# A change to a kernel

A Trainium2 kernel in Tile for eight cores. Each change is traced through the code before it is run; then its result is given, and at the end why.

## The inputs

From the reference program:

~~~python
D_MODEL = 1024
BATCH = 1
SEQ = 256
DEPTH = 2
D_MIX = D_MODEL
SB_WIDTH = D_MIX // 2
CONV_WIDTH = D_MIX - SB_WIDTH
SB_HEAD_DIM = 64
SB_HEADS = SB_WIDTH // SB_HEAD_DIM
CONV_K = 3
Q_BLOCK = 128
D_FF = 7 * D_MODEL // 2
N_EXPERTS = 8
TOP_K = 2
D_PLE = 256
N_DENSE = (DEPTH + 1) // 2
N_MOE = DEPTH // 2
D_IN_PROJ = 3 * SB_WIDTH + 3 * CONV_WIDTH
EPS = 1e-6
kernel_name = "hybrid_stickbreak_shortconv_moe_ple"
_drawn_inputs = setup_float32
def setup_float32(seed: int = 0) -> dict:
    key = jax.random.key(0)
    ks = jax.random.split(key, 24)
    def nrm(k, shape, scale):
        return jax.random.normal(k, shape, jnp.float32) * scale
    def gain(k, shape):
        return 1.0 + 0.02 * jax.random.normal(k, shape, jnp.float32)
    return {
        "x": nrm(ks[0], (BATCH, SEQ, D_MODEL), 1.0),
        "p": nrm(ks[1], (DEPTH, BATCH, SEQ, D_PLE), 1.0),
        "mix_norm_g": gain(ks[2], (DEPTH, D_MODEL)),
        "w_in": nrm(ks[3], (DEPTH, D_MODEL, D_IN_PROJ), D_MODEL ** -0.5),
        "q_norm_g": gain(ks[4], (DEPTH, SB_HEAD_DIM)),
        "k_norm_g": gain(ks[5], (DEPTH, SB_HEAD_DIM)),
        "conv_w": nrm(ks[6], (DEPTH, CONV_K, CONV_WIDTH), CONV_K ** -0.5),
        "conv_b": nrm(ks[7], (DEPTH, CONV_WIDTH), 0.02),
        "attn_out_g": gain(ks[8], (DEPTH, SB_WIDTH)),
        "conv_out_g": gain(ks[9], (DEPTH, CONV_WIDTH)),
        "w_o": nrm(ks[10], (DEPTH, D_MIX, D_MODEL), D_MIX ** -0.5),
        "ffn_norm_g": gain(ks[11], (DEPTH, D_MODEL)),
        "dense_w1": nrm(ks[12], (N_DENSE, D_MODEL, D_FF), D_MODEL ** -0.5),
        "dense_w3": nrm(ks[13], (N_DENSE, D_MODEL, D_FF), D_MODEL ** -0.5),
        "dense_w2": nrm(ks[14], (N_DENSE, D_FF, D_MODEL), D_FF ** -0.5),
        "router_w": nrm(ks[15], (N_MOE, D_MODEL, N_EXPERTS), D_MODEL ** -0.5),
        "moe_w1": nrm(ks[16], (N_MOE, N_EXPERTS, D_MODEL, D_FF), D_MODEL ** -0.5),
        "moe_w3": nrm(ks[17], (N_MOE, N_EXPERTS, D_MODEL, D_FF), D_MODEL ** -0.5),
        "moe_w2": nrm(ks[18], (N_MOE, N_EXPERTS, D_FF, D_MODEL), D_FF ** -0.5),
        "ple_norm_g": gain(ks[19], (DEPTH, D_MODEL)),
        "ple_gate_w": nrm(ks[20], (DEPTH, D_MODEL, D_MODEL), D_MODEL ** -0.5),
        "ple_proj_w": nrm(ks[21], (DEPTH, D_PLE, D_MODEL), D_PLE ** -0.5),
    }
def setup_float32(seed=0):
    import zlib
    import numpy as np
    out = dict(_drawn_inputs(seed))
    spreads = {}
    factors = {'q_norm_g': 3.925,
     'k_norm_g': 7.594,
     'attn_out_g': 2.98,
     'conv_out_g': 2.71,
     'ple_norm_g': 29.512,
     'ffn_norm_g': 3.111}
    for name, (base, spread) in spreads.items():
        noise = np.random.default_rng([zlib.crc32(name.encode()), seed]).standard_normal(out[name].shape)
        drawn = base * np.exp(spread * noise) if base else spread * noise
        out[name] = __import__('jax').numpy.asarray(drawn.astype(out[name].dtype))
    for name, factor in factors.items():
        out[name] = (out[name] * factor).astype(out[name].dtype)
    return out
def setup_inputs():
    return {k: jnp.asarray(v).astype(jnp.bfloat16) for k, v in setup_float32(0).items()}
~~~

## The kernel

This version passes the check below. Parts that the changes do not touch are left out, as marked.

~~~python
from concourse import mybir
import concourse.bass as bass
AX = ("core_a", "core_b", "hbm")
BF = mybir.dt.bfloat16
F16 = mybir.dt.float16
F32 = mybir.dt.float32
F32R = mybir.dt.float32r
U32 = mybir.dt.uint32
I32 = mybir.dt.int32
AF = mybir.ActivationFunctionType
ALU = mybir.AluOpType
EPS = 1e-6
# ... lines 13 to 30 left out
def kernel(tc, ins, outs):
    nc = tc.nc
    V, S, T, P = nc.vector, nc.scalar, nc.tensor, nc.gpsimd
    from contextlib import ExitStack
    with ExitStack() as es:
        cst = es.enter_context(tc.sbuf_pool(name="cst", bufs=1))
        tmp = es.enter_context(tc.sbuf_pool(name="tmp", bufs=1))
        ring = es.enter_context(tc.sbuf_pool(name="ring", bufs=NR))
        early_es = ExitStack()
        early = early_es.enter_context(tc.sbuf_pool(name="early", bufs=1))
        psp = es.enter_context(tc.psum_pool(name="psp", bufs=2))
        def pA(shape=(128, 512), dt=F32):
            return psp.tile(list(shape), dt, name="pA")
        def pB(shape=(128, 512), dt=F32):
            return psp.tile(list(shape), dt, name="pB")
        def pS(shape=(128, 512), dt=F32):
            return psp.tile(list(shape), dt, name="pS")
# ... lines 48 to 51 left out
        def table(name, after=()):
            t = S.preload_act_table_set(name)
            for a in after:
                tc.add_manual_dep(t.ins, a.ins.name, NOSYNC, reason="table")
            es.enter_context(tc.issue_after(t.ins))
        ET = mybir.EngineType
        es.enter_context(tc.manual_schedule(engines={ET.PE, ET.Activation, ET.DVE}))
        table("natural_log_exp_and_others")
        mxd = cst.tile([128, 2, 8, 128], F16, name="mxd")
        h1d = cst.tile([128, 2, 8, 128], F16, name="h1d")
# ... lines 62 to 75 stand in the diff
        def exchange(dst, src, **kw):
            s = cc.sems[semi[0]]
            semi[0] += 1
            inc = cc.remote_dma_broadcast_einops(dst, src, remote_sem=s, **kw)
            cc.wait_inc(s, inc, acquire=[dst])
        def allgather(dst, src):
            exchange(dst, src, repeat="R p f -> S p R f")
        def alltoall(dst, src):
            exchange(dst, src, rearrange="R p S f -> S p R f")
        pend = []
        mark_t = cst.tile([128, 1], F32, name="mark_t")
        def window(n):
            if not n:
                return
            trig = cc.last_trigger
            m = P.memset(mark_t[:], 0.0)
            tc.add_manual_dep(m.ins, trig.ins.name, NOSYNC, reason="window")
            for _ in range(n):
                if pend:
                    i = pend.pop(0)()
                    tc.add_manual_dep(i.ins, m.ins.name, SYNC, reason="window")
# ... lines 97 to 102 stand in the diff
        D2 = P.dma_start
        L(out=xt[:, 0, :], in_=xr[:, 0, :])
        L(out=xt[:, 1, :], in_=xr[:, 1, :])
        pid_sp = nc.sync.partition_id()
        nc.scalar.dma_start(out=G[0:16, :], in_=ins["mix_norm_g"].rearrange("l (j p) -> (l j) p", p=128))
        win = [early.tile([128, 8, 6, 64], BF, name=f"win{l}") for l in range(2)]
        def win_loads(l):
            v = ins["w_in"][l].rearrange("(j p) (s n) -> p j s n", p=128, s=6)
            return [
                (lambda slot=slot, seg=seg: L(out=win[l][:, :, slot, :], in_=v[:, :, seg, bass.ds(pid_sp * 64, 64)]))
                for slot, seg in ((0, 0), (1, 3), (2, 1), (3, 4), (4, 2), (5, 5))
            ]
        for f in win_loads(0):
            f()
        xo = early.tile([128, 2, 128], BF, name="xo")
        L(out=xo[:], in_=xr[:, :, bass.ds(pid_sp * 128, 128)])
        D2(out=G[64:66, 0:64], in_=ins["q_norm_g"][:, :])
        D2(out=G[66:68, 0:64], in_=ins["k_norm_g"][:, :])
        D2(out=G[64:70, 64:128], in_=ins["conv_w"].rearrange("l i c -> (l i) c"))
# ... lines 122 to 129 stand in the diff
            return [
                lambda: L(out=wo[l][0:64], in_=ins["w_o"][l, 0:512].rearrange("(r p) n -> p r n", p=64)),
                lambda: L(out=wo[l][64:128], in_=ins["w_o"][l, 512:1024].rearrange("(r p) n -> p r n", p=64)),
            ]
        def gw_loads(l):
            return [lambda: L(out=gw[l][:], in_=ins["ple_gate_w"][l].rearrange("(j p) n -> p j n", p=128))]
        for f in wo_loads(0):
            f()
        dw1 = ring.tile([128, 4096], BF, name="wk")
        dw3 = ring.tile([128, 4096], BF, name="wk")
        dw2 = ring.tile([128, 4096], BF, name="wk")
        w1v = dw1[:, 0:3584].rearrange("p (j f) -> p j f", j=8)
        w3v = dw3[:, 0:3584].rearrange("p (j f) -> p j f", j=8)
        w2v = dw2[0:112].rearrange("p (k n) -> p k n", k=4)
        for t, nm in ((w1v, "dense_w1"), (w3v, "dense_w3")):
            v = ins[nm][0].rearrange("(j p) f -> p j f", p=128)
# ... lines 146 to 165 stand in the diff
        def moe_load(nm, g, hh):
            def go():
                if hh == 0:
                    k = len(mw)
                    mw[nm, g] = (late2[0] if NR <= k < NR + NL else ring).tile([128, 4096], BF, name="wk")
                t = mw[nm, g]
                if nm == "moe_w2":
                    o = t[:].rearrange("p (k n) -> p k n", k=4)[:, hh * 2 : hh * 2 + 2]
                    i = ins[nm][0, 0, g * 512 : g * 512 + 512].rearrange("(k p) n -> p k n", p=128)[:, hh * 2 : hh * 2 + 2]
                else:
                    o = t[:].rearrange("p (j f) -> p j f", j=8)[:, hh * 4 : hh * 4 + 4]
                    i = ins[nm][0, 0].rearrange("(j p) f -> p j f", p=128)[:, hh * 4 : hh * 4 + 4, g * 512 : g * 512 + 512]
                return L(out=o, in_=i)
# ... lines 179 to 182 left out
        idb = cst.tile([128, 128], BF, name="idb")
        V.tensor_scalar(out=idb[:], in0=d[:], scalar1=0.0, scalar2=None, op0=ALU.is_equal)
        onb = cst.tile([128, 128], BF, name="onb")
        V.memset(onb[:], 1.0)
        epsc = cst.tile([128, 1], F32, name="epsc")
        V.memset(epsc[:], EPS)
        on32 = cst.tile([128, 64], F32, name="on32")
# ... lines 190 to 192 left out
        GT = cst.tile([128, 72], F32, name="GT")
        warm0 = pW((128, 128))
        for _ in range(14):
            T.matmul(warm0[:], onb[:], onb[:], start=True, stop=True)
        xT = early.tile([128, 2, 8, 128], F16, name="xT")
        sqx = tmp.tile([128, 2, 8, 128], BF, name="sq")
        for b in range(2):
            for h in range(2):
                hs = slice(h * 4, h * 4 + 4)
# ... lines 202 to 210 left out
        for _ in range(8):
            T.matmul(warm0[:], onb[:], onb[:], start=True, stop=True)
        idh = cst.tile([128, 128], F16, name="idh")
# ... lines 214 to 218 left out
        ngm = cst.tile([128, 2, 128], BF, name="ngm")
        P.memset(ngm[:, 0], 0.0)
        P.tensor_scalar(out=ngm[:, 1], in0=d[:], scalar1=0.0, scalar2=-1e30, op0=ALU.is_le, op1=ALU.mult)
        tris = cst.tile([128, 128], BF, name="tris")
        P.tensor_scalar(out=tris[:], in0=d[:], scalar1=0.0, scalar2=None, op0=ALU.is_gt)
        ng32 = cst.tile([128, 128], F32, name="ng32")
        P.memset(ng32[:], -1.0)
        obd = cst.tile([128, 128], BF, name="obd")
        P.memset(obd[:], 0.0)
        P.memset(obd[0:64, 0:64], 1.0)
        P.memset(obd[64:128, 64:128], 1.0)
        mhalf = cst.tile([128, 2], F32, name="mhalf")
        P.memset(mhalf[:], -0.5)
        io8 = cst.tile([128, 8], F32, name="io8")
# ... lines 233 to 245 stand in the diff
                V.tensor_scalar(out=t3[:, j].bitcast(F16), in0=t3[:, j], scalar1=GT[:, col + j : col + j + 1], scalar2=None, op0=ALU.mult)
        def scale_win(l, js):
            for j in js:
                w = win[l][:, j].rearrange("p s n -> p (s n)")
                V.tensor_scalar(out=w.bitcast(F16), in0=w, scalar1=GT[:, l * 8 + j : l * 8 + j + 1], scalar2=None, op0=ALU.mult)
        def squares(src, b):
            sq = sqt[0]
            V.tensor_tensor(out=sq[:, b, 0:3], in0=src[:, b, 0:3], in1=src[:, b, 0:3], op=ALU.mult)
            S.activation(sq[:, b, 5:8], src[:, b, 5:8], AF.Square)
            V.tensor_tensor(out=sq[:, b, 3:5], in0=src[:, b, 3:5], in1=src[:, b, 3:5], op=ALU.mult)
        sqt = [None]
        def new_sq():
            sqt[0] = tmp.tile([128, 2, 8, 128], BF, name="sq")
            return sqt[0]
        JS = (0, 1, 2, 5, 6, 7, 3, 4)
        def warm(n, ps=None):
            if ps is None:
                ps = pW((128, 128))
            for _ in range(n):
                T.matmul(ps[:, 0:128], onb[:], onb[:], start=True, stop=True)
        def colsum(ps, sq, b, ones):
            for i, j in enumerate(JS):
                T.matmul(ps, ones, sq[:, b, j], start=(i == 0), stop=(i == 7))
        def rsq(out, in_, scale, lnt=None):
            t = out if lnt is None else lnt
            S.activation(t, in_, AF.Ln, bias=epsc[0 : out.shape[0]], scale=scale)
            return S.activation(out, t, AF.Exp, scale=-0.5)
        hres = [None]
        hres[0] = early.tile([128, 2, 128], F32, name="hresx")
        def own_x():
            ps = pS((128, 2, 128), BF)
# ... lines 277 to 282 stand in the diff
        hi = slice(64, 128)
        lo = slice(0, 64)
        def mix(l, hT, sq, hooks):
            w = win[l]
            for b in range(2):
                if sq is None:
                    sq = new_sq()
                if l:
                    squares(hT, b)
            def hook(name):
                for f in hooks.get(name, ()):
                    f()
            def W(m, j):
                t = w[:, j, 2 * m : 2 * m + 2, :].rearrange("p a n -> p (a n)")
                return t.bitcast(F16) if l else t
            pq = [pA((128, 2, 128)) for b in range(2)]
# ... lines 299 to 425 stand in the diff
            o = [pA((128, 128)) for b in range(2)]
            scr = pW((128, 128))
            r = early.tile([128, 2, 128], F16, name="rm")
            lnt = early.tile([128, 2, 128], F32, name="lnm")
            ms = early.tile([128, 2, 8, 128], F16, name="big")
            for b in range(2):
                squares(mxd, b)
            for f in hooks:
                f()
            for b in range(2):
                colsum(s[b][:], sq, b, obd[:])
                rsq(r[:, b], s[b][:], 1.0 / 512, lnt[:, b])
# ... lines 438 to 462 stand in the diff
            def second(k, b):
                for m in range(8):
                    T.matmul(o[b * 2 + m // 4][:, m % 4], w2v[:, k, m * 128 : m * 128 + 128], a[0:112, k, b], start=(k == 0 and m % 4 == 0), stop=(k == 3), skip_group_check=True)
# ... lines 466 to 472 stand in the diff
                V.tensor_tensor(out=u1[0:112], in0=y[0:112, 0], in1=r[0:112], op=ALU.mult)
                sg = early.tile([128, 2, 128], F32, name="sg", bufs=2)
                last[:] = [S.activation(sg[0:112], u1[0:112], AF.Silu)]
                u3 = early.tile([128, 2, 128], F32, name="u3", bufs=2)
                V.tensor_tensor(out=u3[0:112], in0=y[0:112, 1], in1=r[0:112], op=ALU.mult)
                V.tensor_tensor(out=a[0:112, f], in0=u3[0:112], in1=sg[0:112], op=ALU.mult)
                for g in hooks.get(f, ()):
# ... lines 480 to 495 stand in the diff
            for b in range(2):
                second(0, b)
            y3 = pA((128, 2, 2, 128))
            for b in range(2):
                first(3, y3, b)
            act(2, y2)
# ... lines 502 to 506 left out
            table("natural_log_exp_and_others", last)
            for b in range(2):
                second(3, b)
                V.tensor_copy(pay[:, b, 0:4], o[b * 2][:])
                S.copy(pay[:, b, 4:8], o[b * 2 + 1][:])
                alltoall(ffd[:, b], pay[:, b])
        def ple_pT(l):
            ps = pS((128, 2, 2, 128), BF)
            for b in range(2):
                for k in range(2):
                    T.transpose(ps[:, k, b], pt[:, l, b, k * 128 : k * 128 + 128], idb[:])
            pT = early.tile([128, 2, 2, 128], BF, name="pT")
            V.tensor_copy(pT[:], ps[:])
            return pT
        pp0 = early.tile([128, 2, 128], F32, name="pp0")
        pp1 = cst.tile([128, 2, 128], F32, name="pp1")
        def ple_proj0():
            pT = ple_pT(0)
# ... lines 525 to 531 stand in the diff
            for b in range(2):
                for k in range(2):
                    T.matmul(ps[:, b], pT[:, k, b], pw[:, 1, k], start=(k == 0), stop=(k == 1))
            V.tensor_scalar(out=pp1[:], in0=ps[:], scalar1=0.5, scalar2=None, op0=ALU.mult)
        mix(
            0,
            xT,
# ... lines 539 to 562 stand in the diff
                3: [lambda: scale_rows(gw[0], 32)],
            }
        )
        ple_proj0()
        warm(8)
        ps = [pS((128, 128)) for b in range(2)]
        h2 = early.tile([128, 2, 128], F32, name="h2r")
        pay = tmp.tile([128, 2, 128], F16, name="hpay")
        for b in range(2):
            for j in range(8):
                T.matmul(ps[b][:], idh[:], ffd[:, b, j], start=(j == 0), stop=(j == 7))
            V.tensor_tensor(out=pay[:, b], in0=ps[b][:], in1=h1[:, b], op=ALU.add)
            allgather(h2d[:, b], pay[:, b])
        for b in range(2):
            V.tensor_tensor(out=h2[:, b], in0=ps[b][:], in1=h1[:, b], op=ALU.add)
# ... lines 578 to 620 stand in the diff
        for b in range(2):
            ps = pS((128, 128))
            lg = pB((128, 9))
            T.transpose(ps[:], hg[:, b], idf[:])
            T.matmul(lg[:, 0:8], hg[:, b], rw32[:], start=True, stop=True)
            T.matmul(lg[:, 8:9], hs[:, b], on32[:, 0:1], start=True, stop=True)
            S.copy(pay1[:, b, 0:64].bitcast(F16), ps[:])
            V.tensor_copy(pay1[:, b, 64:73], lg[:])
            allgather(tkd[:, b], pay1[:, b])
        early_es.close()
        late = es.enter_context(tc.sbuf_pool(name="late", bufs=1, reuse_waits="tile"))
        late2.append(es.enter_context(tc.sbuf_pool(name="late2", bufs=NL, reuse_waits="tile")))
        window(60)
        ps = pA((128, 2, 128))
        for b in range(2):
# ... lines 636 to 642 stand in the diff
        V.tensor_reduce(out=red[:], in_=tkd[:, :, :, 64:73].rearrange("p b r e -> p b e r"), axis=mybir.AxisListType.X, op=ALU.add)
        rt = small([128, 2], "rt")
        rsq(rt[:], red[:, :, 8], 1.0 / 1024)
        mxv = small([128, 2, 8], "mxv")
        for b in range(2):
            V.max(mxv[:, b], red[:, b, 0:8])
        mkb = small([128, 2, 8], "mkb", BF)
        V.tensor_tensor(out=mkb[:], in0=red[:, :, 0:8], in1=mxv[:, :, 1:2].broadcast_to([128, 2, 8]), op=ALU.is_ge)
        ps = pS((128, 2, 8))
        T.matmul(ps[:, 0], tris[:], mkb[:, 0], start=True, stop=True)
        T.matmul(ps[:, 1], tris[:], mkb[:, 1], start=True, stop=False)
        T.matmul(ps[:, 1], onb[:], mkb[:, 0], start=False, stop=True)
        warm(8)
        sr = small([128, 2, 8], "sr")
        V.tensor_tensor(out=sr[:], in0=mkb[:], in1=rt[:].unsqueeze(2).broadcast_to([128, 2, 8]), op=ALU.mult)
        own = small([128, 2, 2], "own")
        V.tensor_copy(own[:, 1, :].unsqueeze(2), sr[:, :, bass.ds(pid_v, 1)])
        V.tensor_copy(own[:, 0, :].unsqueeze(2), ps[:, :, bass.ds(pid_v, 1)])
# ... lines 661 to 663 left out
        pos = small([128, 2, 8], "pos")
        V.tensor_copy(pos[:], ps[:])
        g2 = small([128, 2, 2], "g2")
# ... lines 667 to 673 stand in the diff
            for j in range(4):
                for b in range(2):
                    T.matmul(ps[:, j], tkd[:, b, q * 4 + j, 0:64].bitcast(F16), sel[:, b], start=(b == 0), stop=(b == 1))
# ... lines 677 to 683 stand in the diff
        cm = late.tile([128, 8, 2, C], F16, name="cm")
        combT = late.tile([128, 8, 2, 128], F16, name="combT")
        def down(g, h):
# ... lines 687 to 689 left out
        for g in range(7):
            y = [pA((128, 4, C)), pB((128, 4, C))]
            for yi, nm in ((0, "moe_w1"), (1, "moe_w3")):
                w = mw[nm, g][:].rearrange("p (j f) -> p j f", j=8)
                for f in range(4):
                    for j in range(8):
                        T.matmul(y[yi][:, f], w[:, j, f * 128 : f * 128 + 128], X[:, j], start=(j == 0), stop=(j == 7))
# ... lines 697 to 758 left out
        def finish_layer(main):
# ... lines 760 to 762 left out
            pay = tmp.tile([128, 2, 128], F16, name="hpay")
# ... lines 764 to 776 left out
            sq = new_sq()
            g = pA((128, 2, 128))
            ssq = pS((128, 2))
            r = small([128, 2], "rt")
            sg = tmp.tile([128, 2, 128], F32, name="sgp")
# ... lines 782 to 856 left out
        with tc.If(fullest > C):
            y2 = late.tile([128, 8, 2, 128], F16, name="y2")
            z2 = V.memset(y2[:], 0.0)
            for st in stores:
                tc.add_manual_dep(z2.ins, st.ins.name, SYNC, reason="the output buffer is received into again")
# ... lines 862 to 868 left out
~~~

## The check

Each version is built for the chip and then run in the instruction-level simulator with its race detector on. The run must end, and the outputs must be finite and agree with the reference within bounds. A version can fail by a data race, a semaphore race, a deadlock, NaN or inf, wrong values, a read of memory that it has not written, or a refusal by the build. The simulator fills memory that was never written with NaN and refuses most reads of bytes that still belong to an earlier tile. Tile gives a tile its slot at its first write; tiles of one tag take their slots in the order in which the code first writes them, while other ready work may be reordered; a deadlock over slots is found when the kernel is built.

## Change 1, to the kernel above

~~~diff
--- before.py
+++ after.py
@@ -62,14 +62,15 @@
         ffd = cst.tile([128, 2, 8, 128], F16, name="ffd")
         h2d = cst.tile([128, 2, 8, 128], F16, name="h2d")
         h3d = h1d
+        ssd = cst.tile([128, 8, 2], F32, name="ssd")
         tkd = cst.tile([128, 2, 8, 80], F32, name="tkd")
         yyd = ffd[:, 0]
         oud = mxd[:].bitcast(BF)
         cc = es.enter_context(
             tc.collective(
                 replica_groups=[list(range(8))],
-                shared_outs=[t[:] for t in (mxd, h1d, ffd, h2d, tkd)],
-                sems=25,
+                shared_outs=[t[:] for t in (mxd, h1d, ssd, ffd, h2d, tkd)],
+                sems=26,
             )
         )
         semi = [0]
@@ -97,6 +98,7 @@
         pid_v = nc.vector.partition_id()
         G = cst.tile([72, 128], BF, name="G")
         V.memset(G[:], 0.0)
+        G2 = cst.tile([32, 128], BF, name="G2")
         xt = early.tile([128, 2, 1024], BF, name="xt")
         xr = ins["x"][0].rearrange("(b p) d -> p b d", p=128)
         L = nc.sync.dma_start
@@ -122,8 +124,8 @@
         D2(out=G[70:72, 64:128], in_=ins["conv_b"][:, :])
         D2(out=G[48:64, 0:64], in_=ins["attn_out_g"].rearrange("l (r p) -> (l r) p", p=64))
         D2(out=G[48:64, 64:128], in_=ins["conv_out_g"].rearrange("l (r p) -> (l r) p", p=64))
-        D2(out=G[16:32, :], in_=ins["ffn_norm_g"].rearrange("l (j p) -> (l j) p", p=128))
-        D2(out=G[32:48, :], in_=ins["ple_norm_g"].rearrange("l (j p) -> (l j) p", p=128))
+        D2(out=G2[0:16, :], in_=ins["ffn_norm_g"].rearrange("l (j p) -> (l j) p", p=128))
+        D2(out=G2[16:32, :], in_=ins["ple_norm_g"].rearrange("l (j p) -> (l j) p", p=128))
         wo = [early.tile([128, 8, 128], BF, name=f"wo{l}") for l in range(2)]
         gw = [(cst if l else early).tile([128, 8, 128], BF, name=f"gw{l}") for l in range(2)]
         def wo_loads(l):
@@ -146,20 +148,16 @@
             for hh in range(2):
                 L(out=t[:, hh * 4 : hh * 4 + 4], in_=v[:, hh * 4 : hh * 4 + 4])
         v = ins["dense_w2"][0].rearrange("(k p) n -> p k n", p=112)
-        L(out=w2v[:, 0:2], in_=v[:, 0:2])
-        for f in win_loads(1)[0:3]:
-            f()
-        pend.append(lambda: L(out=w2v[:, 2:4], in_=v[:, 2:4]))
+        pend += [lambda h=h: L(out=w2v[:, h * 2 : h * 2 + 2], in_=v[:, h * 2 : h * 2 + 2]) for h in range(2)]
         pw = early.tile([128, 2, 2, 128], BF, name="pw")
         pt = early.tile([128, 2, 2, 256], BF, name="pt")
         rw = cst.tile([128, 8], BF, name="rw")
-        pend += gw_loads(0)
         def p_loads(l):
             return [
                 lambda: L(out=pw[:, l], in_=ins["ple_proj_w"][l].rearrange("(k p) n -> p k n", p=128)),
                 lambda: L(out=pt[:, l], in_=ins["p"][l, 0].rearrange("(b p) d -> p b d", p=128)),
             ]
-        pend += p_loads(0) + p_loads(1) + win_loads(1)[3:6]
+        pend += p_loads(0) + p_loads(1) + gw_loads(0) + win_loads(1)
         pend += wo_loads(1) + [lambda: L(out=rw[:], in_=ins["router_w"][0])] + gw_loads(1)
         mw = {}
         late2 = []
@@ -233,13 +231,18 @@
         P.iota(io8[:], [[1, 8]], base=0, channel_multiplier=0, allow_small_or_imprecise_dtypes=True)
         ioc = cst.tile([128, C], F16, name="ioc")
         P.iota(ioc[:], [[1, C]], base=0, channel_multiplier=0, allow_small_or_imprecise_dtypes=True)
-        gown = cst.tile([128, 1], F32, name="gown")
+        gown = cst.tile([128, 2], F32, name="gown")
         def gains():
             gps = pB((128, 72), BF)
             T.transpose(gps[:], G[:], idb[0:72, 0:72])
-            V.tensor_copy(GT[:, 16:72], gps[:, 16:72])
+            V.tensor_copy(GT[:, 48:72], gps[:, 48:72])
             V.tensor_scalar(out=GT[0:64, 64:66], in0=GT[0:64, 64:66], scalar1=0.125, scalar2=None, op0=ALU.mult)
-            V.tensor_copy(gown[:], GT[:, bass.ds(pid_v + 24, 1)])
+        def gains2():
+            gps = pB((128, 32), BF)
+            T.transpose(gps[:], G2[:], idb[0:32, 0:32])
+            V.tensor_copy(GT[:, 16:48], gps[:])
+            V.tensor_copy(gown[:, 0:1], GT[:, bass.ds(pid_v + 16, 1)])
+            V.tensor_copy(gown[:, 1:2], GT[:, bass.ds(pid_v + 24, 1)])
             V.tensor_scalar(out=GT[:, 40:48], in0=GT[:, 40:48], scalar1=16.0, scalar2=None, op0=ALU.mult)
         def scale_rows(t3, col, js=range(8)):
             for j in js:
@@ -277,6 +280,9 @@
             for b in range(2):
                 T.transpose(ps[:, b], xo[:, b], idb[:])
             S.copy(hres[0][:], ps[:])
+        hxg = early.tile([128, 2, 128], F32, name="tt")
+        def scale_x():
+            V.tensor_scalar(out=hxg[:], in0=hres[0][:], scalar1=gown[:, 0:1], scalar2=None, op0=ALU.mult)
         cu = [early.tile([128, 2 + 256], F32, name=f"cu{l}") for l in range(2)]
         for l in range(2):
             P.memset(cu[l][:, 0:2], 0.0)
@@ -299,127 +305,183 @@
             ssq = [pS((128, 128)) for b in range(2)]
             scr = pW((128, 128))
             p3 = pW((128, 2, 128))
-            sqk, v1, lnr, r, r2, pk, rq, qn, kn, z, aa, nn, ww = ([None, None] for _ in range(13))
+            sqk, v1, lnr, pk, rq, qn, kn, z, aa, nn, ww = ([None, None] for _ in range(11))
+            r = early.tile([128, 2, 128], F32, name="r")
+            r2 = early.tile([128, 2, 128], F32, name="r2")
+            ur = early.tile([128, 2, 128], F32, name="ur")
+            tt = early.tile([128, 2, 128], F32, name="tt")
+            pay = early.tile([128, 2, 128], F16, name="mpay")
+            cw = 64 + 3 * l
+            for b in range(2):
+                sqk[b] = early.tile([64, 2, 128], F32R, name=f"sqk{b}")
+                v1[b] = early.tile([64, 128], F32, name=f"v1{b}")
+                rq[b] = early.tile([64, 2, 128], F32, name=f"rq{b}")
+                lnr[b] = early.tile([128, 128], F32, name=f"lnr{b}")
+                aa[b] = early.tile([128, 2, 128], F32, name=f"aa{b}")
             def proj(b, m):
                 for j in range(8):
                     T.matmul(pq[b][:, m], W(m, j), hT[:, b, j], start=(j == 0), stop=(j == 7))
-                if m:
-                    sqk[b] = early.tile([64, 2, 128], F32R, name=f"sqk{b}")
-                    S.activation(sqk[b][:], pq[b][lo], AF.Square)
-            def sums(b):
-                colsum(ssq[b][:], sq, b, onb[:])
-                v1[b] = early.tile([64, 128], F32, name=f"v1{b}")
-                V.tensor_scalar(out=v1[b][:], in0=ssq[b][lo], scalar1=EPS / 1024, scalar2=EPS * EPS, op0=ALU.mult, op1=ALU.add)
+            def proj3(b):
+                for j in range(8):
+                    T.matmul(p3[:, b], W(2, j), hT[:, b, j], start=(j == 0), stop=(j == 7))
             def qk_sums(b):
                 pk[b] = pB((64, 2, 128))
                 T.matmul(pk[b][:], on32r[:], sqk[b][:], start=True, stop=True)
-                rq[b] = early.tile([64, 2, 128], F32, name=f"rq{b}")
-                V.scalar_tensor_tensor(out=rq[b][:], in0=pk[b][:], scalar=1.0 / 64, in1=v1[b][:].unsqueeze(1).broadcast_to([64, 2, 128]), op0=ALU.mult, op1=ALU.add)
-                rsq(rq[b][:], rq[b][:], 1.0)
-            def proj3(b):
-                for j in range(8):
-                    T.matmul(p3[:, b], W(2, j), hT[:, b, j], start=(j == 0), stop=(j == 7))
-            def token_r(b):
-                lnr[b] = early.tile([128, 128], F32, name=f"lnr{b}")
-                S.activation(lnr[b][:], ssq[b][:], AF.Ln, bias=epsc[:], scale=1.0 / 1024)
-                S.activation(r[:, b], lnr[b][:], AF.Exp, scale=-0.5)
-                S.activation(r2[hi, b], lnr[b][hi], AF.Exp, scale=-1.0)
-            def qk(b):
-                kn[b] = early.tile([64, 128], F32, name=f"kn{b}")
-                V.scalar_tensor_tensor(out=kn[b][:], in0=pq[b][lo, 1], scalar=GT[lo, 66 + l : 67 + l], in1=rq[b][:, 1], op0=ALU.mult, op1=ALU.mult)
-                qn[b] = early.tile([64, 128], F32, name=f"qn{b}")
-                V.scalar_tensor_tensor(out=qn[b][:], in0=pq[b][lo, 0], scalar=GT[lo, 64 + l : 65 + l], in1=rq[b][:, 0], op0=ALU.mult, op1=ALU.mult)
+            def logits(b):
                 z[b] = pB((128, 2, 128))
                 T.matmul(z[b][:, 0 : b + 1], idb[:], ngm[:, 1 - b : 2], start=True, stop=False)
                 for kb in range(b + 1):
                     T.matmul(z[b][:, kb], kn[kb][:], qn[b][:], start=False, stop=(kb == b))
-            r = early.tile([128, 2, 128], F32, name="r")
-            r2 = early.tile([128, 2, 128], F32, name="r2")
-            if l == 0:
-                for b in range(2):
-                    proj(b, 0)
-                sums(0)
-                for b in range(2):
-                    proj(b, 1)
-                sums(1)
-                for b in range(2):
-                    qk_sums(b)
-                hook("gains")
-            else:
-                for b in range(2):
-                    for m in range(2):
-                        proj(b, m)
-                for b in range(2):
-                    sums(b)
-                    qk_sums(b)
-            for b in range(2):
-                lnr[b] = early.tile([128, 128], F32, name=f"lnr{b}")
-                aa[b] = early.tile([128, 2, 128], F32, name=f"aa{b}")
-            S.activation(lnr[0][:], ssq[0][:], AF.Ln, bias=epsc[:], scale=1.0 / 1024)
-            proj3(0)
-            qk(0)
-            hook("dve_a")
-            proj3(1)
-            qk(1)
-            S.activation(r[:, 0], lnr[0][:], AF.Exp, scale=-0.5)
-            S.activation(aa[0][:, 0], z[0][:, 0], AF.Abs)
-            S.activation(r2[hi, 0], lnr[0][hi], AF.Exp, scale=-1.0)
-            S.activation(aa[0][:, 0], aa[0][:, 0], AF.Exp, scale=-1.0)
-            S.activation(lnr[1][:], ssq[1][:], AF.Ln, bias=epsc[:], scale=1.0 / 1024)
-            S.activation(aa[0][:, 0], aa[0][:, 0], AF.Ln, bias=1.0)
-            S.activation(aa[1][:], z[1][:], AF.Abs)
-            S.activation(r[:, 1], lnr[1][:], AF.Exp, scale=-0.5)
-            S.activation(aa[1][:], aa[1][:], AF.Exp, scale=-1.0)
-            S.activation(r2[hi, 1], lnr[1][hi], AF.Exp, scale=-1.0)
-            S.activation(aa[1][:], aa[1][:], AF.Ln, bias=1.0)
-            def soft(b):
-                nk = b + 1
-                nn[b] = early.tile([128, 2, 128], F32, name=f"nn{b}")
-                V.scalar_tensor_tensor(out=nn[b][:, 0:nk], in0=z[b][:, 0:nk], scalar=0.0, in1=aa[b][:, 0:nk], op0=ALU.max, op1=ALU.add)
+            def later(b):
                 if b:
                     T.matmul(z[b][:, 0:2], trin[:], nn[b][:], start=False, stop=False, skip_group_check=True)
                     T.matmul(z[b][:, 0], ng32[:], nn[b][:, 1], start=False, stop=True, skip_group_check=True)
                 else:
                     T.matmul(z[b][:, 0], trin[:], nn[b][:, 0], start=False, stop=True, skip_group_check=True)
+            def a_sqk(b):
+                S.activation(sqk[b][:], pq[b][lo], AF.Square)
+            def a_lnr(b):
+                S.activation(lnr[b][:], ssq[b][:], AF.Ln, bias=epsc[:], scale=1.0 / 1024)
+            def a_r(b):
+                S.activation(r[:, b], lnr[b][:], AF.Exp, scale=-0.5)
+            def a_r2(b):
+                S.activation(r2[hi, b], lnr[b][hi], AF.Exp, scale=-1.0)
+            def a_rq1(b):
+                S.activation(rq[b][:], rq[b][:], AF.Ln, bias=epsc[0:64], scale=1.0)
+            def a_rq2(b):
+                S.activation(rq[b][:], rq[b][:], AF.Exp, scale=-0.5)
+            def a_soft(b, i):
+                t = aa[b][:, 0 : b + 1]
+                if i == 0:
+                    S.activation(t, z[b][:, 0 : b + 1], AF.Abs)
+                elif i == 1:
+                    S.activation(t, t, AF.Exp, scale=-1.0)
+                else:
+                    S.activation(t, t, AF.Ln, bias=1.0)
+            def a_w(b):
                 ww[b] = early.tile([128, 2, 128], F16, name=f"ww{b}")
-                S.activation(ww[b][:, 0:nk], z[b][:, 0:nk], AF.Exp)
+                S.activation(ww[b][:, 0 : b + 1], z[b][:, 0 : b + 1], AF.Exp)
+            def d_v1(b):
+                V.tensor_scalar(out=v1[b][:], in0=ssq[b][lo], scalar1=EPS / 1024, scalar2=EPS * EPS, op0=ALU.mult, op1=ALU.add)
+            def d_rq(b):
+                V.scalar_tensor_tensor(out=rq[b][:], in0=pk[b][:], scalar=1.0 / 64, in1=v1[b][:].unsqueeze(1).broadcast_to([64, 2, 128]), op0=ALU.mult, op1=ALU.add)
+            def d_qk(b):
+                kn[b] = early.tile([64, 128], F32, name=f"kn{b}")
+                V.scalar_tensor_tensor(out=kn[b][:], in0=pq[b][lo, 1], scalar=GT[lo, 66 + l : 67 + l], in1=rq[b][:, 1], op0=ALU.mult, op1=ALU.mult)
+                qn[b] = early.tile([64, 128], F32, name=f"qn{b}")
+                V.scalar_tensor_tensor(out=qn[b][:], in0=pq[b][lo, 0], scalar=GT[lo, 64 + l : 65 + l], in1=rq[b][:, 0], op0=ALU.mult, op1=ALU.mult)
+            def d_nn(b):
+                nk = b + 1
+                nn[b] = early.tile([128, 2, 128], F32, name=f"nn{b}")
+                V.scalar_tensor_tensor(out=nn[b][:, 0:nk], in0=z[b][:, 0:nk], scalar=0.0, in1=aa[b][:, 0:nk], op0=ALU.max, op1=ALU.add)
+            def d_ur(b):
+                V.tensor_tensor(out=ur[hi, b], in0=pq[b][hi, 0], in1=r2[hi, b], op=ALU.mult)
+            def d_cu(b):
+                V.tensor_tensor(out=cu[l][hi, 2 + b * 128 : 130 + b * 128], in0=pq[b][hi, 1], in1=ur[hi, b], op=ALU.mult)
+            def d_conv(b, i):
+                c = cu[l][hi, b * 128 + 2 - i : b * 128 + 130 - i]
+                if i == 0:
+                    V.tensor_scalar(out=tt[hi, b], in0=c, scalar1=GT[hi, cw + 2 : cw + 3], scalar2=GT[hi, 70 + l : 71 + l], op0=ALU.mult, op1=ALU.add)
+                else:
+                    V.scalar_tensor_tensor(out=tt[hi, b], in0=c, scalar=GT[hi, cw + 2 - i : cw + 3 - i], in1=tt[hi, b], op0=ALU.mult, op1=ALU.add)
+            def d_pay(b):
+                V.tensor_tensor(out=pay[hi, b], in0=tt[hi, b], in1=vb[hi, b], op=ALU.mult)
+            if l == 0:
+                for b in range(2):
+                    proj(b, 0)
+                colsum(ssq[0][:], sq, 0, onb[:])
+                for b in range(2):
+                    proj(b, 1)
+                a_lnr(0)
+                a_r2(0)
+                a_sqk(0)
+                a_sqk(1)
+                d_v1(0)
+                d_ur(0)
+                d_cu(0)
+                qk_sums(0)
+                colsum(ssq[1][:], sq, 1, onb[:])
+                qk_sums(1)
+                a_r(0)
+            else:
+                proj(0, 0)
+                proj(0, 1)
+                a_sqk(0)
+                colsum(ssq[0][:], sq, 0, onb[:])
+                d_v1(0)
+                a_lnr(0)
+                qk_sums(0)
+                proj(1, 0)
+                proj(1, 1)
+                a_r2(0)
+                a_r(0)
+                d_ur(0)
+                d_cu(0)
+                a_sqk(1)
+                colsum(ssq[1][:], sq, 1, onb[:])
+                qk_sums(1)
+            for b in range(2):
+                proj3(b)
+            d_rq(0)
+            d_v1(1)
+            a_rq1(0)
+            a_lnr(1)
+            a_rq2(0)
+            d_rq(1)
+            hook("gains")
+            a_rq1(1)
+            a_r2(1)
+            a_rq2(1)
+            a_r(1)
+            warm(8, scr)
+            d_qk(0)
+            d_ur(1)
+            logits(0)
+            a_soft(0, 0)
+            a_soft(0, 1)
+            a_soft(0, 2)
+            d_qk(1)
             warm(6, scr)
-            soft(0)
-            vT = early.tile([64, 2, 128], F16, name="vT")
-            V.tensor_tensor(out=vT[:], in0=p3[lo], in1=r[lo], op=ALU.mult)
+            logits(1)
+            a_soft(1, 0)
+            a_soft(1, 1)
+            a_soft(1, 2)
+            d_cu(1)
+            d_conv(0, 0)
+            vb = early.tile([128, 2, 128], F16, name="vb")
+            V.tensor_tensor(out=vb[:], in0=p3[:], in1=r[:], op=ALU.mult)
+            d_nn(0)
+            warm(5, scr)
+            later(0)
+            a_w(0)
             pv = pS((128, 2, 64), F16)
             for b in range(2):
-                T.transpose(pv[:, b], vT[:, b], idh[lo, lo])
-            warm(5, scr)
-            ur = early.tile([128, 2, 128], F32, name="ur")
-            for b in range(2):
-                V.tensor_tensor(out=ur[hi, b], in0=pq[b][hi, 0], in1=r2[hi, b], op=ALU.mult)
-            for b in range(2):
-                V.tensor_tensor(out=cu[l][hi, 2 + b * 128 : 130 + b * 128], in0=pq[b][hi, 1], in1=ur[hi, b], op=ALU.mult)
+                T.transpose(pv[:, b], vb[lo, b], idh[lo, lo])
+            d_conv(0, 1)
             vt = early.tile([128, 2, 64], F16, name="vt")
             V.tensor_copy(vt[:], pv[:])
-            tt = early.tile([128, 256], F32, name="tt")
-            cw = 64 + 3 * l
-            pay = early.tile([128, 2, 128], F16, name="mpay")
+            d_conv(0, 2)
+            d_pay(0)
+            d_conv(1, 0)
+            d_nn(1)
+            d_conv(1, 1)
+            d_conv(1, 2)
+            d_pay(1)
             av = pS((128, 2, 128))
             def attend(b):
                 for kb in range(b + 1):
                     T.matmul(av[0:64, b], vt[:, kb], ww[b][:, kb], start=(kb == 0), stop=(kb == b))
                 S.copy(pay[lo, b], av[0:64, b])
-            V.tensor_scalar(out=tt[hi], in0=cu[l][hi, 2:258], scalar1=GT[hi, cw + 2 : cw + 3], scalar2=GT[hi, 70 + l : 71 + l], op0=ALU.mult, op1=ALU.add)
-            soft(1)
-            V.scalar_tensor_tensor(out=tt[hi], in0=cu[l][hi, 1:257], scalar=GT[hi, cw + 1 : cw + 2], in1=tt[hi], op0=ALU.mult, op1=ALU.add)
-            V.scalar_tensor_tensor(out=tt[hi], in0=cu[l][hi, 0:256], scalar=GT[hi, cw : cw + 1], in1=tt[hi], op0=ALU.mult, op1=ALU.add)
-            t3 = tt[hi].rearrange("p (b n) -> p b n", b=2)
-            V.tensor_tensor(out=t3, in0=t3, in1=r[hi], op=ALU.mult)
-            V.tensor_tensor(out=pay[hi], in0=t3, in1=p3[hi], op=ALU.mult)
+                allgather(mxd[:, b], pay[:, b])
+            warm(8, scr)
             attend(0)
-            allgather(mxd[:, 0], pay[:, 0])
+            warm(3, scr)
+            later(1)
+            a_w(1)
             warm(6, scr)
             attend(1)
-            allgather(mxd[:, 1], pay[:, 1])
             hook("end")
-            warm(24, scr)
+            warm(18, scr)
         def wo_stage(l, hooks, done):
             sq = new_sq()
             s = [pS((128, 128)) for b in range(2)]
@@ -438,25 +500,24 @@
             warm(10, scr)
             def scaled(b, h):
                 V.tensor_tensor(out=ms[:, b, h * 4 : h * 4 + 4], in0=mxd[:, b, h * 4 : h * 4 + 4], in1=r[:, b].unsqueeze(1).broadcast_to([128, 4, 128]), op=ALU.mult)
-            scaled(0, 0)
-            scaled(0, 1)
-            scaled(1, 0)
+            for b in range(2):
+                for h in range(2):
+                    scaled(b, h)
             for b in range(2):
                 for j in range(8):
                     T.matmul(o[b][:], wo[l][:, j, :].bitcast(F16), ms[:, b, j], start=(j == 0), stop=(j == 7))
                 done(b, o[b])
-                if b == 0:
-                    scaled(1, 1)
             return o
         def ffn0(hooks):
             hT = h1d
-            sq = new_sq()
-            for b in range(2):
-                squares(hT, b)
-            for f in hooks.get("start", ()):
-                f()
-            ssq = pS((128, 2, 128))
-            r = early.tile([128, 2, 128], F32, name="rf")
+            r = early.tile([128, 2, 128], F32, name="r")
+            red = tmp.tile([128, 2], F32, name="rt")
+            V.tensor_reduce(out=red[:], in_=ssd[:].rearrange("p r b -> p b r"), axis=mybir.AxisListType.X, op=ALU.add)
+            ex = rsq(red[:], red[:], 1.0 / 1024)
+            table("silu_and_others", [ex])
+            dg = early.tile([128, 2, 128], F16, name="vb")
+            for b in range(2):
+                V.tensor_scalar(out=dg[:, b], in0=idh[:], scalar1=red[:, b : b + 1], scalar2=None, op0=ALU.mult)
             a = early.tile([128, 4, 2, 128], F16, name="a0")
             o = [pW((128, 4, 128)), pW((128, 4, 128)), pB((128, 4, 128)), pB((128, 4, 128))]
             pay = early.tile([128, 2, 8, 128], F16, name="big")
@@ -466,7 +527,7 @@
             def first(f, y, b):
                 for yi, w in ((0, w1v), (1, w3v)):
                     for j in range(8):
-                        T.matmul(y[0:112, yi, b], w[:, j, f * 112 : f * 112 + 112].bitcast(F16), hT[:, b, j], start=(j == 0), stop=(j == 7))
+                        T.matmul(y[0:112, yi, b], w[:, j, f * 112 : f * 112 + 112], hT[:, b, j], start=(j == 0), stop=(j == 7))
             last = []
             def act(f, y):
                 u1 = early.tile([128, 2, 128], F32, name="u1", bufs=2)
@@ -480,16 +541,15 @@
                     g()
             y0 = pA((128, 2, 2, 128))
             first(0, y0, 0)
-            colsum(ssq[:, 0], sq, 0, onb[:])
             first(0, y0, 1)
-            colsum(ssq[:, 1], sq, 1, onb[:])
-            ex = rsq(r[:], ssq[:], 1.0 / 1024)
-            table("silu_and_others", [ex])
             y1 = pA((128, 2, 2, 128))
-            for b in range(2):
-                first(1, y1, b)
+            first(1, y1, 0)
+            pr = pS((128, 2, 128))
+            T.matmul(pr[:], onb[:], dg[:], start=True, stop=True)
+            V.tensor_copy(r[:], pr[:])
+            first(1, y1, 1)
             act(0, y0)
-            y2 = pA((128, 2, 2, 128))
+            y2 = pS((128, 2, 2, 128))
             for b in range(2):
                 first(2, y2, b)
             act(1, y1)
@@ -525,7 +585,7 @@
             ps = pS((128, 2, 128))
             for k in range(2):
                 T.matmul(ps[:], pw[:, 0, k], pT[:, k], start=(k == 0), stop=(k == 1))
-            V.tensor_scalar(out=pp0[:], in0=ps[:], scalar1=0.5, scalar2=None, op0=ALU.mult)
+            V.tensor_copy(pp0[:], ps[:])
         def ple_proj1():
             pT = ple_pT(1)
             ps = pS((128, 2, 128))
@@ -539,24 +599,28 @@
             sqx,
             {
                 "gains": [gains],
-                "dve_a": [lambda: scale_rows(wo[0], 48, range(4))],
-                "pe_a": [],
-                "end": [own_x, lambda: scale_rows(wo[0], 48, range(4, 8)), lambda: scale_rows(w1v, 16)],
+                "end": [own_x, lambda: scale_rows(wo[0], 48), gains2, scale_x],
             },
         )
-        window(6)
+        window(4)
         pay0 = tmp.tile([128, 2, 128], F16, name="hpay")
         hx = hres[0]
         def send_h1(b, o):
-            V.tensor_tensor(out=pay0[:, b], in0=o[:], in1=hx[:, b], op=ALU.add)
+            V.scalar_tensor_tensor(out=pay0[:, b], in0=o[:], scalar=gown[:, 0:1], in1=hxg[:, b], op0=ALU.mult, op1=ALU.add)
             allgather(h1d[:, b], pay0[:, b])
-        o = wo_stage(0, [lambda: scale_rows(w3v, 16, range(5))], send_h1)
+        o = wo_stage(0, [], send_h1)
         h1 = cst.tile([128, 2, 128], F32, name="h1r")
+        hs = early.tile([128, 2, 128], F32, name="ur")
+        spay = tmp.tile([128, 2], F32, name="spay")
+        ps = pS((128, 2))
         for b in range(2):
             V.tensor_tensor(out=h1[:, b], in0=o[b][:], in1=hx[:, b], op=ALU.add)
-        scale_rows(w3v, 16, range(5, 8))
-        window(15)
-        warm(24)
+            S.activation(hs[:, b], h1[:, b], AF.Square)
+            T.matmul(ps[:, b : b + 1], hs[:, b], on32[:, 0:1], start=True, stop=True)
+        V.tensor_copy(spay[:], ps[:])
+        allgather(ssd[:], spay[:])
+        window(13)
+        warm(12)
         ffn0(
             {
                 2: [lambda: scale_win(1, range(8))],
@@ -578,43 +642,55 @@
         window(3)
         warm(16)
         sq = new_sq()
-        g = pA((128, 2, 128))
-        ssq = pS((128, 2, 128))
+        g = [pA((128, 128)) for b in range(2)]
+        ssq = [pS((128, 128)) for b in range(2)]
+        r = early.tile([128, 2, 128], F32, name="r")
+        sg = tmp.tile([128, 2, 128], F32, name="sgp")
+        lnt = early.tile([128, 2, 128], F32, name="lnm")
+        h3 = early.tile([128, 2, 128], F32, name="h3r")
+        pay = tmp.tile([128, 2, 128], F16, name="hpay")
         for b in range(2):
             squares(h2d, b)
         for b in range(2):
             for j in range(8):
-                T.matmul(g[:, b], gw[0][:, j].bitcast(F16), h2d[:, b, j], start=(j == 0), stop=(j == 7))
-            colsum(ssq[:, b], sq, b, onb[:])
-        r = early.tile([128, 2, 128], F32, name="rf")
-        ex = rsq(r[:], ssq[:], 1.0 / 1024)
-        table("silu_and_others", [ex])
-        sg = tmp.tile([128, 2, 128], F32, name="sgp")
-        V.tensor_tensor(out=sg[:], in0=g[:], in1=r[:], op=ALU.mult)
-        th = S.activation(sg[:], sg[:], AF.Tanh, scale=0.5)
-        table("natural_log_exp_and_others", [th])
-        V.scalar_tensor_tensor(out=sg[:], in0=sg[:], scalar=1.0, in1=pp0[:], op0=ALU.add, op1=ALU.mult)
-        h3 = early.tile([128, 2, 128], F32, name="h3r")
-        pay = tmp.tile([128, 2, 128], F16, name="hpay")
-        for b in range(2):
-            V.tensor_tensor(out=pay[:, b], in0=sg[:, b], in1=h2[:, b], op=ALU.add)
-            allgather(h3d[:, b], pay[:, b])
+                T.matmul(g[b][:], gw[0][:, j].bitcast(F16), h2d[:, b, j], start=(j == 0), stop=(j == 7))
+            colsum(ssq[b][:], sq, b, onb[:])
+        def gate(b, i):
+            t = sg[:, b]
+            if i == 0:
+                S.activation(lnt[:, b], ssq[b][:], AF.Ln, bias=epsc[:], scale=1.0 / 1024)
+            elif i == 1:
+                S.activation(r[:, b], lnt[:, b], AF.Exp, scale=-0.5)
+                V.scalar_tensor_tensor(out=t, in0=g[b][:], scalar=-1.0, in1=r[:, b], op0=ALU.mult, op1=ALU.mult)
+                V.tensor_scalar(out=t, in0=t, scalar1=43.0, scalar2=None, op0=ALU.min)
+            elif i == 2:
+                S.activation(t, t, AF.Exp)
+            elif i == 3:
+                S.activation(t, t, AF.Ln, bias=1.0)
+            elif i == 4:
+                S.activation(t, t, AF.Exp, scale=-1.0)
+            else:
+                V.tensor_tensor(out=t, in0=t, in1=pp0[:, b], op=ALU.mult)
+                V.tensor_tensor(out=pay[:, b], in0=t, in1=h2[:, b], op=ALU.add)
+                allgather(h3d[:, b], pay[:, b])
+        for b, i in ((0, 0), (0, 1), (0, 2), (1, 0), (0, 3), (1, 1), (0, 4), (0, 5), (1, 2), (1, 3), (1, 4), (1, 5)):
+            gate(b, i)
         V.tensor_tensor(out=h3[:], in0=sg[:], in1=h2[:], op=ALU.add)
         window(7)
         warm(20)
         ple_proj1()
         h3g = early.tile([128, 2, 128], F32, name="h3g")
-        V.tensor_scalar(out=h3g[:], in0=h3[:], scalar1=gown[:], scalar2=None, op0=ALU.mult)
-        warm(44)
+        V.tensor_scalar(out=h3g[:], in0=h3[:], scalar1=gown[:, 1:2], scalar2=None, op0=ALU.mult)
+        warm(6)
         rw32 = cst.tile([128, 8], F32, name="rw32")
         mix(1, h3d, None, {"end": [lambda: scale_rows(wo[1], 56), lambda: V.tensor_copy(rw32[:], rw[:])]})
         window(3)
-        hg = early.tile([128, 2, 128], F32, name="hg")
-        hs = early.tile([128, 2, 128], F32, name="hs")
+        hg = early.tile([128, 2, 128], F32, name="r2")
+        hs = early.tile([128, 2, 128], F32, name="ur")
         pay1 = tmp.tile([128, 2, 80], F32, name="tpay")
         P.memset(pay1[:, :, 73:80], 0.0)
         def send_tokens(b, o):
-            V.scalar_tensor_tensor(out=hg[:, b], in0=o[:], scalar=gown[:], in1=h3g[:, b], op0=ALU.mult, op1=ALU.add)
+            V.scalar_tensor_tensor(out=hg[:, b], in0=o[:], scalar=gown[:, 1:2], in1=h3g[:, b], op0=ALU.mult, op1=ALU.add)
             V.tensor_tensor(out=h1[:, b], in0=o[:], in1=h3[:, b], op=ALU.add)
             S.activation(hs[:, b], h1[:, b], AF.Square)
         wo_stage(1, [], send_tokens)
@@ -636,7 +712,7 @@
             T.transpose(ps[:, b], h1[:, b], idf[:])
         h1t = cst.tile([128, 2, 128], F32, name="h1t")
         V.tensor_copy(h1t[:], ps[:])
-        warm(40)
+        warm(30)
         def small(shape, name, dt=F32):
             return tmp.tile(list(shape), dt, name=name)
         red = small([128, 2, 9], "red")
@@ -667,7 +743,6 @@
         V.tensor_tensor(out=g2[:, :, 1], in0=mxv[:, :, 1], in1=mxv[:, :, 0], op=ALU.subtract)
         V.tensor_tensor(out=g2[:, :, 1], in0=g2[:, :, 1], in1=rt[:], op=ALU.mult)
         ex = S.activation(g2[:, :, 1], g2[:, :, 1], AF.Exp)
-        table("silu_and_others", [ex])
         X = late.tile([128, 8, C], F16, name="X")
         for q in range(2):
             ps = pB((128, 4, C))
@@ -677,7 +752,7 @@
             if q == 0:
                 V.tensor_copy(X[:, 0:4], ps[:])
             else:
-                S.copy(X[:, 4:8], ps[:])
+                table("silu_and_others", [S.copy(X[:, 4:8], ps[:])])
         A = late.tile([128, 28, C], F16, name="A")
         warm(10)
         yo = [pW((128, 4, C)), pW((128, 4, C))]
~~~

### Trace

**Step 1. Hunks in order.**
- `ssd` [128,8,2] F32 joins the shared outputs; `sems` 25→26.
- `G2` [32,128] takes the ffn and ple gains that were `G[16:48]`.
- `pend` is reordered: both `w2v` halves and all six `win_loads(1)` become deferred.
- `gown` grows to two columns; `gains` copies GT 48:72; new `gains2` fills GT 16:48.
- `hxg` takes tag "tt".
- `mix` is rewritten; `vb` F16 replaces `vT`, and `tt`/`pay` are handled per b.
- `wo_stage` reorders `scaled`.
- `ffn0` takes its token scale from `ssd`; `y2` moves from pA to pS; `w1v`/`w3v` are no longer bitcast.
- `pp0` loses the 0.5.
- `send_h1` sends gained values; a new `ssd` exchange; windows 6/15 become 4/13.
- The layer 0 gate uses Exp/Ln instead of Tanh; `hg`, `hs` take tags "r2", "ur".
- `warm(40)` becomes 30; the silu table moves after the X copy.

**Step 2. Exchange count and shape.** Printed exchanges: mixes 4, h1 2, ffd 2, h2 2, h3 2, tkd 2, which is 14; the others are in lines left out. One more exchange is added, and `sems` goes up by one with it, to 26. `allgather(ssd[:], spay[:])` maps [128,2] to [128,8,2], the pattern of [128,128] to [128,8,128]. A row is 8 bytes. `tkd` is padded from 73 to 80 columns; does that imply a size rule? The Trainium skill, on DMA, makes transfers under 512 B a matter of line rate, and `mxd` rows are 256 B. No printed line refuses 8 bytes; a residual doubt about the library stays.

**Step 3. Gains.** `G2[0:16]` and `G2[16:32]` cover all 32 rows before the transpose with `idb[0:32, 0:32]`. Column 16+pid is ffn layer 0, 24+pid layer 1, 32:40 ple layer 0, 40:48 ple layer 1 (×16 as before). Is any column read before `gains2`? `d_qk`, `d_conv` read 64:72 and `scale_rows(wo[0], 48)` reads 48:56, from `gains`. `scale_x` follows `gains2` and `own_x` in the "end" list. Column 32 is read in `ffn0`'s hook 3. All written first.

**Step 4. `pend` by hand.** Now 2 (w2) + 4 (p) + 1 (gw0) + 6 (win1) + 2 (wo1) + 1 (rw) + 1 (gw1) = 17. `window(4)` issues both w2 halves, `pw[:,0]` and `pt[:,0]`; `window(13)` issues the other 13. These precede `second`, `ple_proj0`, `scale_win(1, ...)` and `scale_rows(gw[0], 32)` in code. Expert loads before `late2` exists: formerly 6+15+3+7+3−13 = 21, now 4+13+3+7+3−17 = 13. Fewer ring slots are asked early, so no new ring wait and no early index of `late2`.

**Step 5. Can PSUM slots in `mix` cycle?** The pB order of first writes is pk0, pk1, gps, z0, z1, gps2 over two banks. gps waits for `d_rq(0)`, z0 for `d_rq(1)`; both stand before the hook on the DVE. z1 waits for the copies in `gains`, ahead of `d_qk(0)`. gps2 waits for z0, last read by `a_w(0)`. pS: ssq0, ssq1, pv, av, own_x; pv waits for `a_lnr(0)`/`d_v1(0)`, av for those of b=1, own_x for the `vt` copy. Each release precedes its waiter.

**Step 6. Can the engine orders cycle?** For l=0, PE `qk_sums(0)` needs `a_sqk(0)`, after `a_lnr(0)` and `a_r2(0)`, which need only colsum 0, earlier on PE. DVE `d_ur(0)` needs `a_r2(0)`; `d_cu(0)` needs `proj(0,1)`. For l=1, `a_sqk(0)` comes after `proj(0,1)`, and `a_sqk(1)` follows `proj(1,·)`. At the tail, ACT's copy in `attend(0)` precedes `a_w(1)`; it needs `ww[0]` and `vt`, neither depending on `a_w(1)`. `later(1)` needs `d_nn(1)`, fed by `a_soft(1,2)`, earlier on ACT. No cycle.

**Step 7. Arithmetic of `mix`.** `d_conv(b,i)` reads from b*128+2−i: b=0 gives 2,1,0 and b=1 gives 130,129,128, with columns cw+2, cw+1, cw; the old slices match. Block 0 needs only columns 0:130, so `d_cu(0)` and the memset suffice; `d_cu(1)` precedes `d_conv(1,0)`. `vb` is p3·r on 128 partitions, all written by `a_r`; `tt*vb` equals the old two products. The two SBUF inputs of `d_pay` both start at partition 64, so the Vector page's different-quadrant case does not arise.

**Step 8. Shared tags.** "tt": mix0's tile ends at `d_pay(1)`; `hxg` is first written in `scale_x`, last read in `send_h1`, before mix1. "ur": mix0, `hs` (ended by the ones matmul), mix1, second `hs`. "r": mix0, ffn0, gate, mix1. "vb" and `dg` have equal size and alternate. "r2": `hg` comes after `d_ur(1)`. Creation of `hxg` before mix0's `tt` is harmless, since the slot comes at first write. "rf", old "hg" and "hs" go, so space shrinks.

**Step 9. `ffn0`.** The payload is o·g + hx·g, the weights are unscaled, so the product is the same. `hs` [feature, token] as stationary with a ones column gives [token,1]; the second `start=True` clears bits, not data, as the PSUM page states. `red[n,b]` becomes a diagonal, and `onb` times it puts red[n,b] on every partition. BF weights against F16 moving data already occur in layer 0's `W`. pS order: ps, pr, y2; ps is freed by the `spay` copy before y2. y3 in pA waits for y0, freed in `act(0, y0)`. `r` is written before `act`.

**Step 10. Cross-core reuse.** `h3d` is `h1d`. A peer sends h3 after receiving this core's h2, which needs this core's ffd, sent after `second(3, b)`. Matmuls complete in program order, per the Trainium skill's tensor engine page, so every `first` has read `h1d`. The old DVE and ACT reads of `h1d` are gone. `ssd` is received into once.

**Step 11. The gate.** t = min(−x, 43); exp, ln(1+·), exp(−·) gives sigmoid(x). e^43 is 4.7e18, finite; large positive x gives ln 1 = 0 and 1. The old (tanh(x/2)+1)·0.5·pp is the same, so dropping 0.5 from `pp0` agrees. Exp and Ln sit in the loaded set, reloaded at `ffn0`'s end. The later silu load now follows the last Exp and the X copy; a copy is in every set.

**Step 12. Forecast.** No fault was followed to failure. The riskiest new access is the read of `ssd` by `tensor_reduce`, closed by `cc.wait_inc(s, inc, acquire=[dst])` inside `exchange`, with its own semaphore of the 26. What remains open is the 8-byte row and the lines left out. The version is expected to pass.

Verdict before the run: it passes the check (chance of passing: 84 in 100).

### Result

The version passed the check.

## Why change 1 passed

A near version deadlocked:

~~~text
concourse.bass_interp.DeadlockException: Deadlock detected!
Tile ur_1105 (needed by I-1165, InstTensorTensor from kernel.py::378) is waiting for a slot of tag 'ur' (without tag= or offset=, a tile's tag is its name) of pool 'early' (bufs=1); all of that tag's slots are held by ur_589.
Tile pB_1217 (needed by I-1218, InstMatmult from kernel.py::332) is waiting for a slot of tag 'pB' (without tag= or offset=, a tile's tag is its name) of pool 'psp' (bufs=2); all of that tag's slots are held by pB_1145, pB_1176.
If the tiles on a line above must be live at the same time, raise bufs= for their tag or give some of them another tag.
[cut]
~~~

From that version to this one:

~~~diff
--- before.py
+++ after.py
@@ -663,4 +663,5 @@
                 S.activation(r[:, b], lnt[:, b], AF.Exp, scale=-0.5)
                 V.scalar_tensor_tensor(out=t, in0=g[b][:], scalar=-1.0, in1=r[:, b], op0=ALU.mult, op1=ALU.mult)
+                V.tensor_scalar(out=t, in0=t, scalar1=43.0, scalar2=None, op0=ALU.min)
             elif i == 2:
                 S.activation(t, t, AF.Exp)
@@ -686,4 +687,5 @@
         window(3)
         hg = early.tile([128, 2, 128], F32, name="r2")
+        hs = early.tile([128, 2, 128], F32, name="ur")
         pay1 = tmp.tile([128, 2, 80], F32, name="tpay")
         P.memset(pay1[:, :, 73:80], 0.0)
~~~

The change makes tag `ur` of pool `early` (one slot) serve four tiles in turn: layer 0's `ur` in `mix`, the `hs` holding squares of `h1` before `ffn0`, layer 1's `ur`, and the `hs` that `send_tokens` fills. The last needs its own tile. The line `hs = early.tile([128, 2, 128], F32, name="ur")` after layer 1's `mix` supplies it, so the first `hs` ends at its matmul with `on32[:, 0:1]`.

The near version lacks that line. It also lacks the `min` with 43.0, which works on `t` in place and takes no new slot. The name `hs` in `send_tokens`, and in the router loop's `T.matmul(lg[:, 8:9], hs[:, b], ...)`, then means the earlier tile, live across `mix(1, ...)`. Layer 1's `ur` waits for a slot that is released only by work after it. The message reports the wait: `ur_1105`, needed by an `InstTensorTensor` from line 378, waits for `ur_589`. Counted from the hunk header of change 1, line 378 is the write in `d_ur` and line 332 the first matmul of `logits`. Layer 0's `ur` ended at `d_cu(1)`, so `ur_589` is the old `hs`.

The `pB` line likely follows from it. In layer 1 `d_ur(0)` precedes `d_rq(0)` on the scheduled Vector queue, so neither `pk` tile is freed and `logits(0)` gets no bank. The rule, that a tile keeps its slot until its last accessor, is the builder's; the message names only the holder and the waiter. No program results, so nothing reaches a chip.

The trace in hindsight. Step 8 decided it: it lists the four users of "ur" in order, ends the first `hs` at "the ones matmul" and names a "second `hs`". It did not ask what the name would mean without that second tile. Recounted: 17 deferred loads, 30 window issues against 17, so 13 expert loads, formerly 21; 14 printed exchanges. Step 4's "no new ring wait" rests on left-out lines, as does the number of the other exchanges. The pass settles the 8-byte `ssd` row for builder and simulator only.

To carry over. When a change moves tiles onto a shared single-slot tag and reuses a Python name, check that each later use through a closure binds to a tile first written after the tag's intervening user, not to the earlier one.
